# A change to a kernel

A Trainium2 kernel in Tile for eight cores. Each change is traced through the code before it is run; then its result is given, and at the end why.

## The inputs

From the reference program:

~~~python
D_MODEL = 2048
BATCH = 1
SEQ = 256
DEPTH = 2
N_MIXERS = 2
N_A_LAYERS = (DEPTH + 1) // 2
N_B_LAYERS = DEPTH // 2
SWA_HEADS = 32
SWA_KV_HEADS = 4
SWA_HEAD_DIM = D_MODEL // SWA_HEADS
SWA_GROUP = SWA_HEADS // SWA_KV_HEADS
SWA_WINDOW = 128
SWA_BLOCK = SWA_WINDOW
SWA_QKV_COLS = (SWA_HEADS + 2 * SWA_KV_HEADS) * SWA_HEAD_DIM
DIFF_HEADS = 16
DIFF_HEAD_DIM = D_MODEL // (2 * DIFF_HEADS)
DIFF_V_DIM = 2 * DIFF_HEAD_DIM
Q_BLOCK = 128
MEM_LEN = 256
X_HEADS = 4
X_HEAD_DIM = 128
X_WIDTH = X_HEADS * X_HEAD_DIM
D_FF = 5632
CONV_WIDTH = 3
RMS_EPS = 1e-6
NEG_INF = -1e30
kernel_name = "hybrid_swa_sink_diffattn_memxattn_convffn"
_drawn_inputs = setup_float32
def setup_float32(seed: int = 0) -> dict:
    key = jax.random.key(0)
    ks = iter(jax.random.split(key, 32))
    f32 = jnp.float32
    def normal(shape, scale):
        return jax.random.normal(next(ks), shape, f32) * scale
    def gain(shape):
        return 1.0 + normal(shape, 0.02)
    out_scale = (2.0 * DEPTH) ** -0.5
    return {
        "x": normal((BATCH, SEQ, D_MODEL), 1.0),
        "mem": normal((BATCH, MEM_LEN, D_MODEL), 1.0),
        "norm_mix": gain((DEPTH, D_MODEL)),
        "norm_cross": gain((DEPTH, D_MODEL)),
        "norm_mem": gain((DEPTH, D_MODEL)),
        "norm_ffn": gain((DEPTH, D_MODEL)),
        "norm_final": gain((D_MODEL,)),
        "swa_w_qkv": normal((N_A_LAYERS, D_MODEL, SWA_QKV_COLS), D_MODEL ** -0.5),
        "swa_w_o": normal((N_A_LAYERS, SWA_HEADS * SWA_HEAD_DIM, D_MODEL), (SWA_HEADS * SWA_HEAD_DIM) ** -0.5 * out_scale),
        "swa_sinks": normal((N_A_LAYERS, SWA_HEADS), 0.5),
        "diff_w_qkv": normal((N_B_LAYERS, D_MODEL, 3 * D_MODEL), D_MODEL ** -0.5),
        "diff_w_o": normal((N_B_LAYERS, DIFF_HEADS * DIFF_V_DIM, D_MODEL), (DIFF_HEADS * DIFF_V_DIM) ** -0.5 * out_scale),
        "diff_lambda_q1": normal((N_B_LAYERS, DIFF_HEAD_DIM), 0.1),
        "diff_lambda_k1": normal((N_B_LAYERS, DIFF_HEAD_DIM), 0.1),
        "diff_lambda_q2": normal((N_B_LAYERS, DIFF_HEAD_DIM), 0.1),
        "diff_lambda_k2": normal((N_B_LAYERS, DIFF_HEAD_DIM), 0.1),
        "diff_subln": gain((N_B_LAYERS, DIFF_V_DIM)),
        "x_w_q": normal((DEPTH, D_MODEL, X_WIDTH), D_MODEL ** -0.5),
        "x_w_kv": normal((DEPTH, D_MODEL, 2 * X_WIDTH), D_MODEL ** -0.5),
        "x_w_o": normal((DEPTH, X_WIDTH, D_MODEL), X_WIDTH ** -0.5 * out_scale),
        "ffn_w_up": normal((DEPTH, D_MODEL, 2 * D_FF), D_MODEL ** -0.5),
        "ffn_conv_w": normal((DEPTH, CONV_WIDTH, 2 * D_FF), CONV_WIDTH ** -0.5),
        "ffn_conv_b": normal((DEPTH, 2 * D_FF), 0.02),
        "ffn_w_down": normal((DEPTH, D_FF, D_MODEL), D_FF ** -0.5 * out_scale),
    }
def setup_float32(seed=0):
    import zlib
    import numpy as np
    out = dict(_drawn_inputs(seed))
    spreads = {}
    factors = {'norm_mix': 4.917,
     'norm_cross': 8.0,
     'norm_mem': 8.0,
     'norm_ffn': 4.617,
     'norm_final': 2.787,
     'swa_sinks': 3.119,
     'diff_lambda_q2': 8.0,
     'diff_subln': 8.0,
     'ffn_conv_b': 4.715}
    for name, (base, spread) in spreads.items():
        noise = np.random.default_rng([zlib.crc32(name.encode()), seed]).standard_normal(out[name].shape)
        drawn = base * np.exp(spread * noise) if base else spread * noise
        out[name] = __import__('jax').numpy.asarray(drawn.astype(out[name].dtype))
    for name, factor in factors.items():
        out[name] = (out[name] * factor).astype(out[name].dtype)
    return out
def setup_inputs():
    return {k: jnp.asarray(v).astype(jnp.bfloat16) for k, v in setup_float32(0).items()}
~~~

## The kernel

This version passes the check below. Parts that the changes do not touch are left out, as marked.

~~~python
import math
import numpy as np
import concourse.bass as bass
from concourse import mybir
BF = mybir.dt.bfloat16
F32 = mybir.dt.float32
F16 = mybir.dt.float16
ALU = mybir.AluOpType
ACT = mybir.ActivationFunctionType
# ... lines 10 to 15 stand in the diff
LAMBDA_INIT = 0.8 - 0.6 * math.exp(-0.3 * 1)
def input_shard_spec():
    return {
        "swa_w_o": (None, ALL, None),
        "swa_sinks": (None, ALL),
        "diff_w_o": (None, ALL, None),
        "ffn_w_down": (None, ALL, None),
    }
def _distance_tables():
    i = np.arange(128)[:, None].astype(np.float32)
    j = np.arange(128)[None, :].astype(np.float32)
    masked = np.float32(1e30)
    cur = np.where(i >= j, i - j, masked)
    swa_prev = np.where(j > i, i - j + 128, masked)
    full_prev = i - j + 128
    return np.concatenate([swa_prev, cur, full_prev], axis=1).astype(np.float32)
def _slope_table():
    t = np.zeros((8, 8), np.float32)
    for r in range(8):
        for k in range(4):
            t[r, k] = -(2.0 ** (-8.0 * (4 * r + k + 1) / 32))
        for k in range(2):
            t[r, 4 + k] = -(2.0 ** (-8.0 * (2 * r + k + 1) / 16))
    return t
def kernel(tc, ins, outs):
    nc = tc.nc
    from contextlib import ExitStack
    with ExitStack() as es:
        _body(tc, nc, ins, outs[0], es)
def _body(tc, nc, ins, out, es):
    V, S, T, G = nc.vector, nc.scalar, nc.tensor, nc.gpsimd
    const = es.enter_context(tc.sbuf_pool(name="const", bufs=1))
    wp = es.enter_context(tc.sbuf_pool(name="wp", bufs=1))
    wk = es.enter_context(tc.sbuf_pool(name="wk", bufs=2))
# ... lines 50 to 70 stand in the diff
        nc.sync.dma_start(out=t[:], in_=src.rearrange("(a p) n -> p a n", p=128))
        return t
    def w4(src):
        shape = [128, src.shape[0] // 128, src.shape[1]]
        t = wp.tile(shape, BF, name="w4", tag="w4", bufs=WB4)
        nc.sync.dma_start(out=t[:], in_=src.rearrange("(a p) n -> p a n", p=128))
        return t
    dist_d = nc.inline_tensor(_distance_tables(), name="dist_tab")
    slope_d = nc.inline_tensor(_slope_table(), name="slope_tab")
    ident_d = nc.inline_tensor(np.eye(128, dtype=np.float32), name="ident_tab")
    identf = ctile([128, 128], F32, "identf")
    S.dma_start(out=identf[:], in_=ident_d[:, :])
    g_nat = ctile([128, 128], BF, "g_nat")
    for n, key in enumerate(("norm_mix", "norm_cross", "norm_mem", "norm_ffn")):
        S.dma_start(out=g_nat[32 * n:32 * n + 32, :], in_=ins[key][:, :].rearrange("l (a p) -> (l a) p", p=128))
    gf_nat = ctile([16, 128], BF, "gf_nat")
    S.dma_start(out=gf_nat[:], in_=ins["norm_final"][:].rearrange("(a p) -> a p", p=128))
    ident = ctile([128, 128], BF, "ident")
    V.tensor_copy(ident[:], identf[:])
    ones_d = ctile([128, 128], F32, "ones_d")
    V.memset(ones_d[:], 1.0 / 2048)
    ones_v = ctile([128, 128], BF, "ones_v")
    V.memset(ones_v[:], 1.0 / 128)
# ... lines 94 to 100 stand in the diff
    G_MIX, G_CROSS, G_MEM, G_FFN, G_FIN = 0, 2, 4, 6, 8
    wq_src = ins["swa_w_qkv"][0]
    w_q0 = w8(wq_src[:, bass.ds(pid * 256, 256)])
    w_kv0 = wp.tile([128, 16, 128], BF, name="w4", tag="w4", bufs=WB4)
    hp = pid // 2
    nc.sync.dma_start(out=w_kv0[:, :, 0:64], in_=wq_src[:, bass.ds(hp * 64 + 2048, 64)].rearrange("(a p) n -> p a n", p=128))
    nc.sync.dma_start(out=w_kv0[:, :, 64:128], in_=wq_src[:, bass.ds(hp * 64 + 2304, 64)].rearrange("(a p) n -> p a n", p=128))
    dist = ctile([128, 384], F32, "dist")
    S.dma_start(out=dist[:], in_=dist_d[:, :])
    slope = ctile([128, 8], F32, "slope")
    G.dma_start(out=slope[:], in_=slope_d[bass.ds(pidg, 1), :].partition_broadcast(128) if False else slope_d[bass.ds(pidg, 1), :].broadcast_to([128, 8]))
    sinkb16 = ctile([128, 4], BF, "sinkb16")
    G.dma_start(out=sinkb16[:], in_=ins["swa_sinks"][:, :].broadcast_to([128, 4]))
    sinkb = ctile([128, 4], F32, "sinkb")
    V.tensor_copy(sinkb[:], sinkb16[:])
    bm0 = ctile([128, 4, 256], F32, "bm0")
    for k in range(4):
        V.tensor_scalar(bm0[:, k, :], dist[:, 0:256], slope[:, k:k + 1], None, ALU.mult)
    bm1 = ctile([128, 2, 256], F32, "bm1")
    lq = ctile([128, 4, 64], BF, "lq")
    for n, key in enumerate(("diff_lambda_q1", "diff_lambda_k1", "diff_lambda_q2", "diff_lambda_k2")):
        G.dma_start(out=lq[:, n, :], in_=ins[key][:, :].broadcast_to([128, 64]))
    gsub16 = ctile([128, 1], BF, "gsub16")
    G.dma_start(out=gsub16[:], in_=ins["diff_subln"][0, :].rearrange("(p o) -> p o", o=1))
    gsub = ctile([128, 1], F32, "gsub")
    lamv = ctile([128, 4], F32, "lamv")
    cw_nat = ctile([88, 128], BF, "cw_nat")
    for l in range(2):
        b0 = 44 * l
        for kind in range(2):
            base = pidg * 704 + 5632 * kind
            G.dma_start(
                out=cw_nat[b0 + 15 * kind:b0 + 15 * kind + 15, :],
                in_=ins["ffn_conv_w"][l, :, bass.ds(base, 640)].rearrange("k (c p) -> k c p", p=128),
            )
            G.dma_start(
                out=cw_nat[b0 + 30:b0 + 33, 64 * kind:64 * kind + 64],
                in_=ins["ffn_conv_w"][l, :, bass.ds(base + 640, 64)],
            )
            G.dma_start(
                out=cw_nat[b0 + 33 + 5 * kind:b0 + 38 + 5 * kind, :],
                in_=ins["ffn_conv_b"][l, bass.ds(base, 640)].rearrange("(c p) -> c p", p=128),
            )
            G.dma_start(
                out=cw_nat[b0 + 43:b0 + 44, 64 * kind:64 * kind + 64],
                in_=ins["ffn_conv_b"][l:l + 1, bass.ds(base + 640, 64)],
            )
    cw = ctile([128, 88], F32, "cw")
    ag_q = [ctile([128, 8, 256], F16, f"ag_q{X}") for X in range(2)]
    ag_f = ag_q
    a2a_o = [ctile([128, 8, 512], F16, f"a2a_o{X}") for X in range(2)]
    a2a_f = [t[:].rearrange("p r f -> p (r f)")[:, 0:2048].rearrange("p (r f) -> p r f", r=8) for t in a2a_o]
    kvall = [ctile([128, 8, 192], F32, "kvall0"), ctile([128, 8, 256], F16, "kvall1")]
    kall = [kvall[0][:, :, 0:128], kvall[1][:, :, 0:128]]
    vall = [kvall[0][:].bitcast(F16)[:, :, 256:384], kvall[1][:, :, 128:256]]
    evout = [t[:].rearrange("p r f -> p (r f)").bitcast(BF) for t in ag_q]
# ... lines 157 to 164 stand in the diff
    def gather(dst, src, pattern="R p f -> S p R f"):
        sem = cc.sems[used[0]]
        used[0] += 1
        inc = cc.remote_dma_broadcast_einops(dst, src[:], remote_sem=sem, repeat=pattern)
        cc.wait_inc(sem, inc, acquire=[dst])
    def alltoall(dst, src):
        dst = dst[:]
        sem = cc.sems[used[0]]
        used[0] += 1
        inc = cc.remote_dma_broadcast_einops(dst, src[:], remote_sem=sem, rearrange="R p S f -> S p R f")
        cc.wait_inc(sem, inc, acquire=[dst])
    h = [ctile([128, 256], F32, f"h{X}") for X in range(2)]
    def kt(t, a):
        return t[:].rearrange("p r (a t) -> p r a t", a=16)[:, :, a, :]
    def rstd_rows(t):
        junk = wk.tile([128, 2048], BF, name="junk", tag="send")
        ms = wk.tile([128, 1], F32, name="ms", tag="ms")
        S.activation(junk[:], t[:], ACT.Square, accum_out=ms[:])
        ln = wk.tile([128, 1], F32, name="lnr", tag="lnr")
        S.activation(ln[:], ms[:], ACT.Ln, bias=eps[:], scale=1.0 / 2048)
        r = wk.tile([128, 1], F32, name="rr", tag="rr")
        S.activation(r[:], ln[:], ACT.Exp, scale=-0.5)
        return r
    def split_diag(r):
        hi = wk.tile([128, 128], BF, name="dgh", tag="dgh", bufs=1)
        V.tensor_scalar(hi[:], ident[:], r[:], None, ALU.mult)
        lo = wk.tile([128, 128], BF, name="dgl", tag="dgl", bufs=1)
# ... lines 192 to 198 stand in the diff
                T.matmul(ps[:, 128 * k:128 * k + 128], t[:, 128 * a:128 * a + 128], dg[n][:], start=(n == 0), stop=(n == 1))
        return ps[:].rearrange("p (a t) -> p a t", a=4)
    def gained(dst_hi, dst_lo, ps, gi, q):
        g = gT[:, gi, 4 * q:4 * q + 4].unsqueeze(2).broadcast_to([128, 4, 128])
# ... lines 203 to 240 stand in the diff
            V.tensor_tensor(dst, hg[:], rb, ALU.mult)
        else:
            V.tensor_tensor(hg[:], hg[:], rb, ALU.mult)
# ... lines 244 to 261 stand in the diff
                    T.matmul(ps[:, 128 * k:128 * k + 128], lhs(j, a), rhs(j), start=(j == 0), stop=(j == nk - 1))
            d = None if split else send[:].rearrange("p s (a t) -> p a s t", a=16)[:, 4 * q:4 * q + 4]
            src = ps[:].rearrange("p (a s t) -> p a s t", a=4, s=8)
            if split:
                d, dl = [
                    send[:, :, 256 * n:256 * n + 256].rearrange("p s (a t) -> p a s t", a=16)[:, 4 * q:4 * q + 4]
                    for n in range(2)
                ]
                S.copy(d, src)
                V.tensor_tensor(dl, src, d, ALU.subtract)
            elif (q + alt) % 2 == 0:
                V.tensor_copy(d, src)
            else:
                S.copy(d, src)
        alltoall(dst, send)
    kz0 = ctile([128, 2, 256], F32, "kz0")
    v0 = ctile([128, 2, 2, 64], F16, "v0")
    kz1 = ctile([128, 2, 2, 256], F16, "kz1")
# ... lines 280 to 324 stand in the diff
        return qT
# ... lines 326 to 372 stand in the diff
        for m in range(2):
            eng = V.tensor_copy if m == 0 else S.copy
            eng(
# ... lines 376 to 388 stand in the diff
        return qT
# ... lines 390 to 445 stand in the diff
        for a in range(16):
            T.matmul(ps[:, 128:256], memT[l][:, a, :], wv[:, a, :], start=(a == 0), stop=(a == 15))
        if l == 0:
            kv = wk.tile([128, 192], F32, name="kvs0", tag="kvs", bufs=1)
            vd = kv[:].bitcast(F16)[:, 256:384]
        else:
            kv = wk.tile([128, 256], F16, name="kvs1", tag="kvs", bufs=1)
            vd = kv[:, 128:256]
        S.mul(kv[:, 0:128], ps[:, 0:128], 128.0 ** -0.5)
        S.copy(vd, ps[:, 128:256])
        gather(kvall[l][:], kv)
    qz = [[ctile([128, 4, 128], (F32, F16)[l], f"qz{l}{X}") for X in range(2)] for l in range(2)]
    for X in range(2):
        for l in range(2):
            G.memset(qz[l][X][:], 0.0)
    def cross(X, l, wq, wo):
        n = 2 - l
        if l == 0:
# ... lines 464 to 472 stand in the diff
        qd = qz[l][X][:].rearrange("p c n -> p (c n)")
        qd = bass.AP(tensor=qd.tensor, offset=qd.offset, ap=[qd.ap[0], [160, 4], [1, 16]])
        pq = ps[:, 0:128].rearrange("p (c t) -> p c t", c=4)
# ... lines 476 to 510 stand in the diff
    act5 = [ctile([128, 128], F16, f"act5_{X}") for X in range(2)]
    for X in range(2):
        G.memset(act5[X][:], 0.0)
    def ffn(X, l, wg, wu, wd):
        hn = ag_f[X]
        if X == 0:
            uu[l] = wk.tile([128, 11, 258], F16, name="uu", tag="uu", bufs=1)
            G.memset(uu[l][:, :, 0:2], 0.0)
        u = uu[l]
        off = 2 + 128 * X
        b0 = 44 * l
        ab = wk.tile([128, 11, 128], F16, name="ab", tag="ab")
        def wcol(kind, c):
            w = (wg, wu)[kind][c // 2]
            return lambda a: w[:, a, 128 * (c % 2):128 * (c % 2) + (128 if c < 5 else 64)]
        def conv(slot, ps_ap, w_of, bias):
            acc = wk.tile([128, 128], F32, name="acc", tag="acc", bufs=4)
            S.activation(acc[:], ps_ap, ACT.Identity, bias=cw[:, bias:bias + 1], scale=cw[:, w_of(2):w_of(2) + 1])
            V.scalar_tensor_tensor(acc[:], u[:, slot, off - 1:off + 127], cw[:, w_of(1):w_of(1) + 1], acc[:], ALU.mult, ALU.add)
            V.scalar_tensor_tensor(ab[:, slot, :], u[:, slot, off - 2:off + 126], cw[:, w_of(0):w_of(0) + 1], acc[:], ALU.mult, ALU.add)
        def gate(g, n, up, dst):
            gm = wk.tile([128, 3, 128], F16, name="gm", tag="gm")
            e = wk.tile([128, 3, 128], F32, name="ge", tag="ge", bufs=1)
            p = g.shape[0]
# ... lines 535 to 539 left out
            V.tensor_tensor(dst, g, up, ALU.mult)
            V.tensor_tensor(dst, dst, gmv, ALU.mult)
        act = wk.tile([128, 5, 128], F16, name="act", tag="act")
        for c in range(6):
            ps = psum("pf")
            if c < 5:
                for kind in range(2):
                    w = wcol(kind, c)
                    for a in range(16):
                        T.matmul(ps[:, 128 * kind:128 * kind + 128], w(a), kt(hn, a), start=(a == 0), stop=(a == 15))
                S.copy(u[:, c:c + 6:5, off:off + 128], ps[:, 0:256].rearrange("p (k t) -> p k t", k=2))
                for kind in range(2):
                    conv(5 * kind + c, ps[:, 128 * kind:128 * kind + 128], lambda k, kind=kind: b0 + 15 * kind + 5 * k + c, b0 + 33 + 5 * kind + c)
            else:
                wmix = wmix_of(wg, wu)
                for a in range(16):
                    T.matmul(ps[:, 0:128], wmix(a), kt(hn, a), start=(a == 0), stop=(a == 15))
                S.copy(u[:, 10, off:off + 128], ps[:, 0:128])
                conv(10, ps[:, 0:128], lambda k: b0 + 30 + k, b0 + 43)
            if c == 2:
                gate(ab[:, 0:3, :], 3, ab[:, 5:8, :], act[:, 0:3, :])
# ... lines 561 to 567 stand in the diff
            X, lambda j, a: wd[j][:, 0, 128 * a:128 * a + 128],
            lambda j: act[:, j, :] if j < 5 else act5[X][:], 6, a2a_f[X], X, "pf",
        )
    def wmix_of(wg, wu):
        w = wg[2]
        return lambda a: w[:, a, 128:256]
    def load_ffn(l):
        src = ins["ffn_w_up"][l]
        wg, wu = [], []
        for n in range(3):
            for kind, lst in ((0, wg), (1, wu)):
                base = 5632 * kind + 256 * n
                if n < 2:
                    lst.append(w8(src[:, bass.ds(pid * 704 + base, 256)]))
                else:
                    t = wp.tile([128, 16, 256], BF, name="w8", tag="w8", bufs=WB8)
                    if kind == 0:
                        nc.sync.dma_start(out=t[:, :, 0:192], in_=src[:, bass.ds(pid * 704 + base, 192)].rearrange("(a p) n -> p a n", p=128))
                        lst.append(t)
                    else:
                        nc.sync.dma_start(out=t[:, :, 0:128], in_=src[:, bass.ds(pid * 704 + base, 128)].rearrange("(a p) n -> p a n", p=128))
                        nc.sync.dma_start(out=wg[2][:, :, 192:256], in_=src[:, bass.ds(pid * 704 + base + 128, 64)].rearrange("(a p) n -> p a n", p=128))
                        lst.append(t)
        wd = []
        for c in range(6):
            t = wp.tile([128, 1, 2048], BF, name="w4", tag="w4", bufs=WB4)
            if c < 5:
                nc.sync.dma_start(out=t[:, 0, :], in_=ins["ffn_w_down"][l, 128 * c:128 * c + 128, :])
            else:
                G.memset(t[64:128, 0, :], 0.0)
                nc.sync.dma_start(out=t[0:64, 0, :], in_=ins["ffn_w_down"][l, 640:704, :])
            wd.append(t)
        return wg, wu, wd
# ... lines 601 to 645 stand in the diff
    for k in range(2):
        V.tensor_scalar(bm1[:, k, 0:128], dist[:, 256:384], slope[:, 4 + k:5 + k], None, ALU.mult)
        V.tensor_scalar(bm1[:, k, 128:256], dist[:, 128:256], slope[:, 4 + k:5 + k], None, ALU.mult)
    V.tensor_scalar(gsub[:], gsub16[:], 1.0 - LAMBDA_INIT, None, ALU.mult)
    lp = ctile([128, 2, 64], F32, "lp")
    for n in range(2):
        V.tensor_tensor(lp[:, n, :], lq[:, 2 * n, :], lq[:, 2 * n + 1, :], ALU.mult)
    ls = ctile([128, 2], F32, "ls")
    V.tensor_reduce(ls[:], lp[:], AX.X, ALU.add)
    le = ctile([128, 2], F32, "le")
    S.activation(le[:], ls[:], ACT.Exp)
    V.memset(lamv[:], 1.0)
    for k in (1, 3):
        V.tensor_tensor(lamv[:, k:k + 1], le[:, 1:2], le[:, 0:1], ALU.subtract)
        V.tensor_scalar(lamv[:, k:k + 1], lamv[:, k:k + 1], -LAMBDA_INIT, None, ALU.add)
# ... lines 661 to 676 stand in the diff
    after_ffn(0, 1)
    after_ffn(1, 1)
~~~

## The check

Each version is built for the chip and then run in the instruction-level simulator with its race detector on. The run must end, and the outputs must be finite and agree with the reference within bounds. A version can fail by a data race, a semaphore race, a deadlock, NaN or inf, wrong values, a read of memory that it has not written, or a refusal by the build. The simulator fills memory that was never written with NaN and refuses most reads of bytes that still belong to an earlier tile. Tile gives a tile its slot at its first write; tiles of one tag take their slots in the order in which the code first writes them, while other ready work may be reordered; a deadlock over slots is found when the kernel is built.

## Change 1, to the kernel above

~~~diff
--- before.py
+++ after.py
@@ -10,6 +10,7 @@
 AX = mybir.AxisListType
 WB8 = 6
 WB4 = 7
+SHARED_SLOT = {'o32': 'hg', 'qT0': 'qT', 'oT0': 'oT', 'mine': 'hnc', 'y': 'hnc', 'kvT': 'vT', 'cP': 'P', 'cPT': 'PT', 'cD': 'D', 'sq': 'vT'}
 GROUPS = [list(range(8))]
 ALL = ("core_a", "core_b", "hbm")
 EPS = 1e-6
@@ -50,21 +51,21 @@
     pp = es.enter_context(tc.psum_pool(name="pp", bufs=8))
     def ctile(shape, dt, name):
         return const.tile(shape, dt, name=name)
-    def psum(tag="ps"):
-        return pp.tile([128, 512], F32, name=tag, tag=tag, bufs={"ps": 5, "pf": 3}[tag])
+    def wt(shape, dt, name, X):
+        tag = SHARED_SLOT.get(name, name)
+        return wk.tile(shape, dt, name=f"{name}{X}", tag=f"{tag}{X}", bufs=1)
+    def psum(tag):
+        return pp.tile([128, 512], F32, name=tag, tag=tag, bufs={"p0": 3, "p1": 3, "pf": 2}[tag])
     S.preload_act_table_set("natural_log_exp_and_others")
     pid = nc.sync.partition_id()
     pidg = nc.gpsimd.partition_id()
-    xt = []
+    xs = wp.tile([32, 2048], BF, name="xsh", tag="w4", bufs=WB4)
     for X in range(2):
-        t = wp.tile([128, 2048], BF, name="xt", tag="w4", bufs=WB4)
-        nc.sync.dma_start(out=t[:], in_=ins["x"][0, X * 128:(X + 1) * 128, :])
-        xt.append(t)
-    xs = []
-    for X in range(2):
-        t = wp.tile([16, 2048], BF, name="xsh", tag="w4", bufs=WB4)
-        nc.sync.dma_start(out=t[:], in_=ins["x"][0, bass.ds(pid * 16 + X * 128, 16), :])
-        xs.append(t)
+        nc.sync.dma_start(out=xs[16 * X:16 * X + 16, :], in_=ins["x"][0, bass.ds(pid * 16 + X * 128, 16), :])
+    mt = wp.tile([128, 2048], BF, name="mt", tag="w4", bufs=WB4)
+    nc.sync.dma_start(out=mt[:], in_=ins["mem"][0, bass.ds((pid % 2) * 128, 128), :])
+    mem_lo = wp.tile([128, 16, 128], F16, name="mlo", tag="w4", bufs=WB4)
+    hn0 = [wp.tile([128, 8, 512], F16, name=f"hn0_{X}", tag="w8", bufs=WB8) for X in range(2)]
     def w8(src):
         shape = [128, src.shape[0] // 128, src.shape[1]]
         t = wp.tile(shape, BF, name="w8", tag="w8", bufs=WB8)
@@ -94,7 +95,7 @@
     eps = ctile([128, 1], F32, "eps")
     V.memset(eps[:], EPS)
     gT = ctile([128, 9, 16], F32, "gT")
-    ps = psum()
+    ps = psum("pf")
     T.matmul(ps[:, 0:128], g_nat[:], ident[:], start=True, stop=True)
     T.matmul(ps[:, 128:144], gf_nat[:], ident[0:16, 0:16], start=True, stop=True)
     V.tensor_copy(gT[:].rearrange("p n a -> p (n a)"), ps[:, 0:144])
@@ -157,8 +158,8 @@
     cc = es.enter_context(
         tc.collective(
             replica_groups=GROUPS,
-            shared_outs=[t[:] for t in (*ag_q, *a2a_o, *kvall)],
-            sems=18,
+            shared_outs=[t[:] for t in (*hn0, *ag_q, *a2a_o, *kvall)],
+            sems=20,
         )
     )
     used = [0]
@@ -192,7 +193,7 @@
         V.scalar_tensor_tensor(lo[:], ident[:], r[:], hi[:], ALU.mult, ALU.subtract)
         return hi, lo
     def transposed_scaled(t, dg, q):
-        ps = psum()
+        ps = psum("pf")
         for k in range(4):
             a = 4 * q + k
             for n in range(2):
@@ -203,38 +204,37 @@
         if dst_lo is None:
             V.tensor_tensor(dst_hi[:, 4 * q:4 * q + 4, :], ps, g, ALU.mult)
             return
-        t32 = wk.tile([128, 4, 128], F32, name="t32", tag="t32", bufs=1)
+        t32 = wk.tile([128, 4, 128], F32, name="t32", tag="ge", bufs=1)
         V.tensor_tensor(t32[:], ps, g, ALU.mult)
         S.copy(dst_hi[:, 4 * q:4 * q + 4, :], t32[:])
         V.tensor_tensor(dst_lo[:, 4 * q:4 * q + 4, :], t32[:], dst_hi[:, 4 * q:4 * q + 4, :], ALU.subtract)
-    hn0 = [None, None]
+    def init_resid():
+        ps = psum("p0")
+        for a in range(16):
+            T.matmul(ps[:, 32 * a:32 * a + 32], xs[:, 128 * a:128 * a + 128], ident[0:32, 0:32], start=True, stop=True)
+        for X in range(2):
+            eng = V.tensor_copy if X == 0 else S.copy
+            eng(h[X][:].rearrange("p (a t) -> p a t", a=16), ps[:].rearrange("p (a x t) -> p x a t", a=16, x=2)[:, X])
     def init_half(X):
-        dg = split_diag(rstd_rows(xt[X]))
-        lo = wp.tile([128, 16, 128], F16, name="hlo", tag="w4", bufs=WB4)
-        hi = ag_q[X][:].rearrange("p r f -> p (r f)").rearrange("p (a t) -> p a t", a=16)
-        for q in range(4):
-            gained(hi, lo, transposed_scaled(xt[X], dg, q), G_MIX, q)
-        hn0[X] = (hi, lo)
-    def init_resid(X):
-        ps = psum()
-        for a in range(16):
-            T.matmul(ps[:, 16 * a:16 * a + 16], xs[X][:, 128 * a:128 * a + 128], ident[0:16, 0:16], start=True, stop=True)
-        V.tensor_copy(h[X][:], ps[:, 0:256])
+        both = wt([128, 2, 256], F16, "hnc", X)
+        hi, lo = [both[:, n].rearrange("p (a t) -> p a t", a=16) for n in range(2)]
+        norm_local(X, G_MIX, hi, lo)
+        gather(hn0[X][:], both[:].rearrange("p n f -> p (n f)"))
     def norm_local(X, gi, dst, lo=None):
-        sq = wk.tile([128, 256], F32, name="sqf", tag="ln2", bufs=1)
+        sq = wt([128, 256], F32, "ln2", X)
         S.activation(sq[:], h[X][:], ACT.Square)
-        red = wk.tile([128, 16], F32, name="red", tag="red")
+        red = wt([128, 16], F32, "red", X)
         V.tensor_reduce(red[:], sq[:].rearrange("p (a t) -> p t a", a=16), AX.X, ALU.add)
-        ps = psum()
+        ps = psum(f"p{X}")
         T.matmul(ps[:, 0:16], ones_d[:], red[:], start=True, stop=True)
-        hg = wk.tile([128, 16, 16], F32, name="hg", tag="hg", bufs=1)
+        hg = wt([128, 16, 16], F32, "hg", X)
         V.tensor_tensor(
             hg[:], h[X][:].rearrange("p (a t) -> p a t", a=16),
             gT[:, gi, :].unsqueeze(2).broadcast_to([128, 16, 16]), ALU.mult,
         )
-        ln = wk.tile([128, 16], F32, name="lnl", tag="lnl")
+        ln = wt([128, 16], F32, "lnl", X)
         S.activation(ln[:], ps[:, 0:16], ACT.Ln, bias=eps[:])
-        r = wk.tile([128, 16], F32, name="rl", tag="rl")
+        r = wt([128, 16], F32, "rl", X)
         S.activation(r[:], ln[:], ACT.Exp, scale=-0.5)
         rb = r[:].unsqueeze(1).broadcast_to([128, 16, 16])
         if lo is None:
@@ -244,18 +244,18 @@
             S.copy(dst, hg[:])
             V.tensor_tensor(lo, hg[:], dst, ALU.subtract)
     def add_received(X, buf, n=1):
-        ps = psum()
+        ps = psum(f"p{X}")
         for r in range(8):
             for k in range(n):
                 T.matmul(ps[:, 0:256], ident[:], buf[:, r, 256 * k:256 * k + 256], start=(r == 0 and k == 0), stop=(r == 7 and k == n - 1))
         V.tensor_tensor(h[X][:], h[X][:], ps[:, 0:256], ALU.add)
-    def project_out(X, lhs, rhs, nk, dst, alt, tag="ps", split=False):
+    def project_out(X, lhs, rhs, nk, dst, alt, tag=None, split=False):
         if split:
             send = wk.tile([128, 8, 512], F16, name="send8", tag="send8", bufs=1)
         else:
             send = wk.tile([128, 8, 256], F16, name="send", tag="send")
         for q in range(4):
-            ps = psum(tag)
+            ps = psum(tag or f"p{X}")
             for k in range(4):
                 a = 4 * q + k
                 for j in range(nk):
@@ -280,45 +280,45 @@
     v1 = ctile([128, 2, 256], F16, "v1")
     G.memset(kz0[:], 0.0)
     G.memset(kz1[:], 0.0)
-    def softmax_heads(sc, kn, sink):
-        mx = wk.tile([128, 4], F32, name="mx", tag="mx")
+    def softmax_heads(X, sc, kn, sink):
+        mx = wt([128, 4], F32, "mx", X)
         V.tensor_reduce(mx[:], sc, AX.X, ALU.max)
         if sink:
             V.tensor_tensor(mx[:], mx[:], sinkb[:], ALU.max)
-        nm = wk.tile([128, 4], F32, name="nm", tag="nm")
+        nm = wt([128, 4], F32, "nm", X)
         V.tensor_scalar(nm[:], mx[:], -1.0, None, ALU.mult)
-        P = wk.tile([128, 4, 256], F16, name="P", tag="P")
-        sums = wk.tile([128, 4], F32, name="sums", tag="sums")
+        P = wt([128, 4, kn], F16, "P", X)
+        sums = wt([128, 4], F32, "sums", X)
         for k in range(4):
             S.activation(P[:, k, 0:kn], sc[:, k, :], ACT.Exp, bias=nm[:, k:k + 1], accum_out=sums[:, k:k + 1])
         if sink:
-            se = wk.tile([128, 4], F32, name="se", tag="se")
+            se = wt([128, 4], F32, "se", X)
             V.tensor_tensor(se[:], sinkb[:], nm[:], ALU.add)
             S.activation(se[:], se[:], ACT.Exp)
             V.tensor_tensor(sums[:], sums[:], se[:], ALU.add)
-        r = wk.tile([128, 4], F32, name="rs", tag="rs")
+        r = wt([128, 4], F32, "rs", X)
         V.reciprocal(r[:], sums[:])
         return P, r
-    def diags(r):
-        D = wk.tile([128, 4, 128], F16, name="D", tag="D", bufs=1)
+    def diags(X, r):
+        D = wt([128, 4, 128], F16, "D", X)
         for k in range(4):
             V.tensor_scalar(D[:, k, :], ident[:], r[:, k:k + 1], None, ALU.mult)
         return D
     def qkv0(X):
-        hn = hn0[X]
-        ps = psum()
+        hn = [hn0[X][:, :, 256 * n:256 * n + 256].rearrange("p r (a t) -> p a r t", a=16) for n in range(2)]
+        ps = psum(f"p{X}")
         for j in range(3):
             for a in range(16):
                 for n in range(2):
                     w = w_q0[:, a, 128 * j:128 * j + 128] if j < 2 else w_kv0[:, a, :]
-                    T.matmul(ps[:, 128 * j:128 * j + 128], w, hn[n][:, a, :], start=(a == 0 and n == 0), stop=(a == 15 and n == 1))
-        qT = wk.tile([128, 2, 128], F32, name="qT0", tag="qT0")
+                    T.matmul(ps[:, 128 * j:128 * j + 128], w, hn[n][:, a], start=(a == 0 and n == 0), stop=(a == 15 and n == 1))
+        qT = wt([128, 2, 128], F32, "qT0", X)
         S.mul(qT[:].rearrange("p j t -> p (j t)"), ps[:, 0:256], 0.125)
         V.tensor_copy(kz0[0:64, 0, 128 * X:128 * X + 128], ps[0:64, 256:384])
         V.tensor_copy(kz0[64:128, 1, 128 * X:128 * X + 128], ps[0:64, 256:384])
-        kvT = wk.tile([128, 128], F32, name="kvT", tag="kvT", bufs=1)
+        kvT = wt([128, 128], F32, "kvT", X)
         S.copy(kvT[:], ps[:, 256:384])
-        ps = psum()
+        ps = psum(f"p{X}")
         T.matmul(ps[:, 0:128], kvT[:], identf[:], start=True, stop=True)
         S.copy(v0[:, X, 0, :], ps[:, 64:128])
         V.tensor_tensor(v0[:, X, 1, :], ps[:, 64:128], v0[:, X, 0, :], ALU.subtract)
@@ -326,47 +326,47 @@
     def attn0(X, qT, wo):
         kn = 128 * (X + 1)
         lo = 128 * (1 - X)
-        sc = wk.tile([128, 4, 256], F32, name="sc", tag="sc", bufs=1)
-        for j in range(2):
-            ps = psum()
+        sc = wt([128, 4, kn], F32, "sc", X)
+        for j in range(2):
+            ps = psum(f"p{X}")
             for i in range(2):
                 T.matmul(ps[:, kn * i:kn * i + kn], qT[:, j, :], kz0[:, i, 0:kn], start=True, stop=True)
             V.tensor_tensor(
                 sc[:, 2 * j:2 * j + 2, 0:kn], ps[:, 0:2 * kn].rearrange("p (i k) -> p i k", i=2),
                 bm0[:, 2 * j:2 * j + 2, lo:256], ALU.add,
             )
-        P, r = softmax_heads(sc[:, :, 0:kn], kn, True)
-        PT = wk.tile([128, 2, 4, 128], F16, name="PT", tag="PT")
+        P, r = softmax_heads(X, sc[:, :, 0:kn], kn, True)
+        PT = wt([128, X + 1, 4, 128], F16, "PT", X)
         for b in range(X + 1):
-            ps = psum()
+            ps = psum(f"p{X}")
             for k in range(4):
                 T.matmul(ps[:, 128 * k:128 * k + 128], P[:, k, 128 * b:128 * b + 128], ident[:], start=True, stop=True)
             eng = V.tensor_copy if b == 0 else S.copy
             eng(PT[:, b].rearrange("p k t -> p (k t)"), ps[:])
-        ps = psum()
+        ps = psum(f"p{X}")
         for k in range(4):
             for b in range(X + 1):
                 for n in range(2):
                     T.matmul(ps[:, 64 * k:64 * k + 64], PT[:, b, k, :], v0[:, b, n, :], start=(b == 0 and n == 0), stop=(b == X and n == 1))
-        o = wk.tile([128, 4, 64], F32, name="o32", tag="o32", bufs=1)
+        o = wt([128, 4, 64], F32, "o32", X)
         V.tensor_tensor(o[:], ps[:, 0:256].rearrange("p (k c) -> p k c", k=4), r[:].unsqueeze(2).broadcast_to([128, 4, 64]), ALU.mult)
-        ps = psum()
+        ps = psum(f"p{X}")
         of = o[:].rearrange("p k c -> p (k c)")
         for j in range(2):
             T.matmul(ps[:, 128 * j:128 * j + 128], of[:, 128 * j:128 * j + 128], identf[:], start=True, stop=True)
-        oT = wk.tile([128, 4, 128], F16, name="oT0", tag="oT0", bufs=1)
+        oT = wt([128, 4, 128], F16, "oT0", X)
         S.copy(oT[:, 0:2].rearrange("p j t -> p (j t)"), ps[:, 0:256])
         V.tensor_tensor(oT[:, 2:4].rearrange("p j t -> p (j t)"), ps[:, 0:256], oT[:, 0:2].rearrange("p j t -> p (j t)"), ALU.subtract)
         project_out(X, lambda j, a: wo[j % 2][:, 0, 128 * a:128 * a + 128], lambda j: oT[:, j, :], 4, a2a_o[X], X, split=True)
     def qkv1(X, wq, wkk, wv):
         hn = ag_q[X]
-        qT = wk.tile([128, 2, 128], F16, name="qT", tag="qT")
-        ps = psum()
+        qT = wt([128, 2, 128], F16, "qT", X)
+        ps = psum(f"p{X}")
         for j in range(2):
             for a in range(16):
                 T.matmul(ps[:, 128 * j:128 * j + 128], wq[:, a, 128 * j:128 * j + 128], kt(hn, a), start=(a == 0), stop=(a == 15))
         S.mul(qT[:].rearrange("p j t -> p (j t)"), ps[:, 0:256], 0.125)
-        ps = psum()
+        ps = psum(f"p{X}")
         for j in range(2):
             for a in range(16):
                 T.matmul(ps[:, 128 * j:128 * j + 128], wkk[:, a, 128 * j:128 * j + 128], kt(hn, a), start=(a == 0), stop=(a == 15))
@@ -376,13 +376,13 @@
                 kz1[64 * m:64 * m + 64, :, m, 128 * X:128 * X + 128],
                 ps[64 * m:64 * m + 64, 0:256].rearrange("p (j t) -> p j t", j=2),
             )
-        ps = psum()
+        ps = psum(f"p{X}")
         for j in range(2):
             for a in range(16):
                 T.matmul(ps[:, 128 * j:128 * j + 128], wv[:, a, 128 * j:128 * j + 128], kt(hn, a), start=(a == 0), stop=(a == 15))
-        vT = wk.tile([128, 256], F16, name="vT", tag="vT")
+        vT = wt([128, 256], F16, "vT", X)
         S.copy(vT[:], ps[:, 0:256])
-        ps = psum()
+        ps = psum(f"p{X}")
         for j in range(2):
             T.matmul(ps[:, 128 * j:128 * j + 128], vT[:, 128 * j:128 * j + 128], ident[:], start=True, stop=True)
         V.tensor_copy(v1[:, X, :], ps[:, 0:256])
@@ -390,56 +390,51 @@
     def attn1(X, qT, wo):
         kn = 128 * (X + 1)
         lo = 128 * (1 - X)
-        sc = wk.tile([128, 4, 256], F32, name="sc", tag="sc", bufs=1)
-        for j in range(2):
-            ps = psum()
+        sc = wt([128, 4, kn], F32, "sc", X)
+        for j in range(2):
+            ps = psum(f"p{X}")
             for m in range(2):
                 T.matmul(ps[:, kn * m:kn * m + kn], qT[:, j, :], kz1[:, j, m, 0:kn], start=True, stop=True)
             V.tensor_tensor(
                 sc[:, 2 * j:2 * j + 2, 0:kn], ps[:, 0:2 * kn].rearrange("p (i k) -> p i k", i=2),
                 bm1[:, j, lo:256].unsqueeze(1).broadcast_to([128, 2, kn]), ALU.add,
             )
-        P, r = softmax_heads(sc[:, :, 0:kn], kn, False)
+        P, r = softmax_heads(X, sc[:, :, 0:kn], kn, False)
         V.tensor_tensor(r[:], r[:], lamv[:], ALU.mult)
-        D = diags(r)
-        AT = wk.tile([128, 2, 4, 128], F16, name="PT", tag="PT")
+        D = diags(X, r)
+        AT = wt([128, X + 1, 4, 128], F16, "PT", X)
         for b in range(X + 1):
-            ps = psum()
+            ps = psum(f"p{X}")
             for j in range(2):
                 for m in range(2):
                     T.matmul(ps[:, 128 * j:128 * j + 128], P[:, 2 * j + m, 128 * b:128 * b + 128], D[:, 2 * j + m, :], start=(m == 0), stop=(m == 1))
             eng = V.tensor_copy if b == 0 else S.copy
             eng(AT[:, b, 0:2].rearrange("p k t -> p (k t)"), ps[:, 0:256])
-        po = psum()
+        po = psum(f"p{X}")
         for j in range(2):
             for b in range(X + 1):
                 T.matmul(po[:, 128 * j:128 * j + 128], v1[:, b, 128 * j:128 * j + 128], AT[:, b, j, :], start=(b == 0), stop=(b == X))
-        sq = wk.tile([128, 256], BF, name="sq", tag="sq", bufs=1)
+        sq = wt([128, 256], BF, "sq", X)
         S.activation(sq[:], po[:, 0:256], ACT.Square)
-        pn = psum()
+        pn = psum(f"p{X}")
         T.matmul(pn[:, 0:256], ones_v[:], sq[:], start=True, stop=True)
-        ln = wk.tile([128, 256], F32, name="ln2", tag="ln2", bufs=1)
+        ln = wt([128, 256], F32, "ln2", X)
         S.activation(ln[:], pn[:, 0:256], ACT.Ln, bias=eps[:])
         S.activation(ln[:], ln[:], ACT.Exp, scale=-0.5)
-        oT = wk.tile([128, 2, 128], F16, name="oT", tag="oT")
+        oT = wt([128, 2, 128], F16, "oT", X)
         V.scalar_tensor_tensor(oT[:].rearrange("p j t -> p (j t)"), po[:, 0:256], gsub[:], ln[:], ALU.mult, ALU.mult)
         project_out(X, lambda j, a: wo[j][:, 0, 128 * a:128 * a + 128], lambda j: oT[:, j, :], 2, a2a_f[X], X)
-    mt = wp.tile([128, 2048], BF, name="mt", tag="w4", bufs=WB4)
-    def mem_prepare():
-        nc.sync.dma_start(out=mt[:], in_=ins["mem"][0, bass.ds((pid % 2) * 128, 128), :])
-    memT2 = wk.tile([128, 2, 16, 128], F16, name="memT2", tag="uu", bufs=1)
+    memT2 = wt([128, 2, 16, 128], F16, "uu", X)
     memT = [memT2[:, l] for l in range(2)]
     def mem_norm():
         dg = split_diag(rstd_rows(mt))
-        lo = wk.tile([128, 16, 128], F16, name="mlo", tag="send8", bufs=1)
         for q in range(4):
             ps = transposed_scaled(mt, dg, q)
-            gained(memT[0], lo, ps, G_MEM, q)
+            gained(memT[0], mem_lo, ps, G_MEM, q)
             gained(memT[1], None, ps, G_MEM + 1, q)
-        return lo
-    def mem_kv(l, wkk, wv, lo):
-        parts = [memT[l], lo][:2 - l]
-        ps = psum()
+    def mem_kv(l, wkk, wv):
+        parts = [memT[l], mem_lo][:2 - l]
+        ps = psum("pf")
         for a in range(16):
             for n, m in enumerate(parts):
                 T.matmul(ps[:, 0:128], wkk[:, a, :], m[:, a, :], start=(a == 0 and n == 0), stop=(a == 15 and n == 1 - l))
@@ -464,9 +459,9 @@
             add_received(X, a2a_o[X], 2)
         else:
             add_received(X, a2a_f[X])
-        hn = wk.tile([128, 16, 32], F16, name="hnc", tag="hnc")
+        hn = wt([128, 16, 32], F16, "hnc", X)
         norm_local(X, G_CROSS + l, hn[:, :, 0:16], hn[:, :, 16:32] if l == 0 else None)
-        ps = psum()
+        ps = psum(f"p{X}")
         for c in range(4):
             for a in range(16):
                 T.matmul(ps[:, 32 * c:32 * c + 16 * n], wq[a // 8][:, a % 8, 128 * c:128 * c + 128], hn[:, a, 0:16 * n], start=(a == 0), stop=(a == 15))
@@ -476,35 +471,35 @@
         V.tensor_copy(qd, pq[:, :, 0:16])
         if l == 0:
             V.tensor_tensor(qd, qd, pq[:, :, 16:32], ALU.add)
-        ps = psum()
+        ps = psum(f"p{X}")
         for c in range(4):
             T.matmul(ps[:, 0:256], qz[l][X][:, c, :], kall[l][:, 2 * c:2 * c + 2, :], start=(c == 0), stop=(c == 3))
-        mx = wk.tile([128, 1], F32, name="cmx", tag="cmx")
+        mx = wt([128, 1], F32, "cmx", X)
         V.tensor_reduce(mx[:], ps[:, 0:256], AX.X, ALU.max, negate=True)
-        P = wk.tile([128, 256], F16, name="cP", tag="cP")
-        sm = wk.tile([128, 1], F32, name="csm", tag="csm")
+        P = wt([128, 256], F16, "cP", X)
+        sm = wt([128, 1], F32, "csm", X)
         S.activation(P[:], ps[:, 0:256], ACT.Exp, bias=mx[:], accum_out=sm[:])
-        r = wk.tile([128, 1], F32, name="crs", tag="crs")
+        r = wt([128, 1], F32, "crs", X)
         V.reciprocal(r[:], sm[:])
-        D = wk.tile([128, 128], F16, name="cD", tag="cD")
+        D = wt([128, 128], F16, "cD", X)
         V.tensor_scalar(D[:], ident[:], r[:], None, ALU.mult)
-        ps = psum()
+        ps = psum(f"p{X}")
         for b in range(2):
             T.matmul(ps[:, 128 * b:128 * b + 128], P[:, 128 * b:128 * b + 128], D[:], start=True, stop=True)
-        PT = wk.tile([128, 2, 128], F16, name="cPT", tag="cPT")
+        PT = wt([128, 2, 128], F16, "cPT", X)
         V.tensor_copy(PT[:].rearrange("p b t -> p (b t)"), ps[:, 0:256])
-        ps = psum()
+        ps = psum(f"p{X}")
         for c in range(4):
             for b in range(2):
                 T.matmul(ps[:, 16 * c:16 * c + 16], vall[l][:, 2 * c + b, :], PT[:, b, 32 * c:32 * c + 16], start=(b == 0), stop=(b == 1))
-        oT = wk.tile([128, 4, 16], F16, name="coT", tag="coT")
+        oT = wt([128, 4, 16], F16, "coT", X)
         S.copy(oT[:].rearrange("p c t -> p (c t)"), ps[:, 0:64])
-        ps = psum()
+        ps = psum(f"p{X}")
         for a in range(16):
             for c in range(4):
                 T.matmul(ps[:, 16 * a:16 * a + 16], wo[c][:, 0, 128 * a:128 * a + 128], oT[:, c, :], start=(c == 0), stop=(c == 3))
         V.tensor_tensor(h[X][:], h[X][:], ps[:, 0:256], ALU.add)
-        mine = wk.tile([128, 256], F16, name="mine", tag="mine")
+        mine = wt([128, 256], F16, "mine", X)
         norm_local(X, G_FFN + l, mine[:].rearrange("p (a t) -> p a t", a=16))
         gather(ag_f[X][:], mine)
     uu = [None, None]
@@ -561,7 +556,7 @@
             elif c == 4:
                 gate(ab[:, 3:5, :], 2, ab[:, 8:10, :], act[:, 3:5, :])
             elif c == 5:
-                up5 = wk.tile([64, 1, 128], F16, name="up5", tag="up5")
+                up5 = wk.tile([64, 1, 128], F16, name="up5", tag="up5", bufs=1)
                 S.copy(up5[:, 0, :], ab[64:128, 10, :])
                 gate(ab[0:64, 10:11, :], 1, up5[:], act5[X][0:64].unsqueeze(1))
         project_out(
@@ -601,45 +596,47 @@
     def after_ffn(X, l):
         add_received(X, a2a_f[X])
         if l == 0:
-            mine = wk.tile([128, 256], F16, name="mine", tag="mine")
+            mine = wt([128, 256], F16, "mine", X)
             norm_local(X, G_MIX + 1, mine[:].rearrange("p (a t) -> p a t", a=16))
             gather(ag_q[X][:], mine)
         else:
-            y = wk.tile([128, 16, 16], F16, name="y", tag="y")
+            y = wt([128, 16, 16], F16, "y", X)
             norm_local(X, G_FIN, y[:])
             ys = wk.tile([16, 2048], BF, name="ys", tag="send")
             for q in range(4):
-                ps = psum()
+                ps = psum(f"p{X}")
                 for k in range(4):
                     T.matmul(ps[0:16, 128 * k:128 * k + 128], y[:, 4 * q + k, :], ident[:], start=True, stop=True)
                 eng = V.tensor_copy if q % 2 == 0 else S.copy
                 eng(ys[:, 512 * q:512 * q + 512], ps[0:16, :])
             gather(evout[X], ys, "R p f -> S (R p) f")
             nc.sync.dma_start(out=out[0, 128 * X:128 * X + 128, :], in_=evout[X])
+    def load_xkv(l):
+        return [w4(ins["x_w_kv"][l, :, bass.ds(hp * 128 + 512 * n, 128)]) for n in range(2)]
+    def load_xq(l):
+        return [w8(ins["x_w_q"][l, 1024 * n:1024 * n + 1024, :]) for n in range(2)]
+    def load_xo(l):
+        return [w4(ins["x_w_o"][l, 128 * c:128 * c + 128, :]) for c in range(4)]
+    init_resid()
     init_half(0)
+    init_half(1)
+    wkv0 = load_xkv(0)
+    w_o0 = [w4(ins["swa_w_o"][0, 128 * j:128 * j + 128, :]) for j in range(2)]
+    w_xq0 = load_xq(0)
+    w_xo0 = load_xo(0)
+    wkv1 = load_xkv(1)
+    mem_norm()
     qT_a = qkv0(0)
-    init_half(1)
-    w_o0 = [w4(ins["swa_w_o"][0, 128 * j:128 * j + 128, :]) for j in range(2)]
-    mem_prepare()
-    wkv = []
-    for l in range(2):
-        wkv.append([w4(ins["x_w_kv"][l, :, bass.ds(hp * 128 + 512 * n, 128)]) for n in range(2)])
-        if l == 0:
-            w_xq0 = [w8(ins["x_w_q"][0, 1024 * n:1024 * n + 1024, :]) for n in range(2)]
-            w_xo0 = [w4(ins["x_w_o"][0, 128 * c:128 * c + 128, :]) for c in range(4)]
-    init_resid(0)
-    init_resid(1)
     attn0(0, qT_a, w_o0)
     qT_b = qkv0(1)
-    mem_lo = mem_norm()
-    mem_kv(0, *wkv[0], mem_lo)
-    mem_kv(1, *wkv[1], mem_lo)
+    mem_kv(0, *wkv0)
     attn0(1, qT_b, w_o0)
-    ps = psum()
+    cross(0, 0, w_xq0, w_xo0)
+    mem_kv(1, *wkv1)
+    ps = psum("pf")
     T.matmul(ps[:, 0:88], cw_nat[:], ident[0:88, 0:88], start=True, stop=True)
     V.tensor_copy(cw[:], ps[:, 0:88])
     ffn0_w = load_ffn(0)
-    cross(0, 0, w_xq0, w_xo0)
     cross(1, 0, w_xq0, w_xo0)
     ffn(0, 0, *ffn0_w)
     ffn(1, 0, *ffn0_w)
@@ -661,16 +658,16 @@
     wd_src = ins["diff_w_qkv"][0]
     w1 = [w8(wd_src[:, bass.ds(pid * 256 + 2048 * n, 256)]) for n in range(3)]
     w_o1 = [w4(ins["diff_w_o"][0, 128 * j:128 * j + 128, :]) for j in range(2)]
-    w_xq1 = [w8(ins["x_w_q"][1, 1024 * n:1024 * n + 1024, :]) for n in range(2)]
-    w_xo1 = [w4(ins["x_w_o"][1, 128 * c:128 * c + 128, :]) for c in range(4)]
+    w_xq1 = load_xq(1)
+    w_xo1 = load_xo(1)
+    ffn1_w = load_ffn(1)
     after_ffn(0, 0)
     qT_a = qkv1(0, *w1)
     attn1(0, qT_a, w_o1)
-    ffn1_w = load_ffn(1)
-    cross(0, 1, w_xq1, w_xo1)
     after_ffn(1, 0)
     qT_b = qkv1(1, *w1)
     attn1(1, qT_b, w_o1)
+    cross(0, 1, w_xq1, w_xo1)
     cross(1, 1, w_xq1, w_xo1)
     ffn(0, 1, *ffn1_w)
     ffn(1, 1, *ffn1_w)
~~~

### Trace

1. Hunk by hunk.
- `SHARED_SLOT`, `wt`: per-half tags `name0`/`name1`, bufs=1, some names folded together.
- `psum`: tags p0/p1/pf with 3+3+2 banks.
- `xt` goes. `xs` becomes one [32, 2048] tile on w4. `mt` and `mem_lo` also take tag w4; two `hn0` tiles take w8.
- Collective: `hn0` joins `shared_outs`; sems go 18 to 20.
- `t32` moves to tag "ge". `init_resid` does both halves; `init_half` normalises locally and gathers.
- norm, softmax, attention and cross move their tiles to `wt`; PSUM tags change.
- `memT2` uses `wt(..., "uu", X)`; `mem_lo` leaves send8.
- `up5` gets bufs=1.
- Loads, `mem_norm`, `mem_kv`, `cross` and `load_ffn` are reordered.

2. PSUM: 3+3+2 = 8 banks of [128, 512] F32, 2 KiB each, which is the whole of PSUM. `attn1` holds `po` on p{X}, then takes `pn`; two live out of three. `project_out` uses one bank per q. No bank shortage there.

3. `init_resid`: for a = 0, columns 0:32; a = 15, columns 480:512, the bank end. The operands are `xs[:, ...]` with K=32 and `ident[0:32, 0:32]`. Column 32a+16x+t is read back by "p (a x t) -> p x a t", so `h[0]` receives t from rows 0..15 and `h[1]` from rows 16..31. Both DMAs into `xs` fill rows 0:16 and 16:32, so every row has a writer. Indices agree.

4. `init_half`: `both` is [128, 2, 256] F16, hi and lo viewed as [128, 16, 16]. The gather pattern "R p f -> S p R f" puts f=512 per core, matching `hn0[X]` [128, 8, 512]. `qkv0` slices 256n:256n+256, giving [p, a, 8, 16] per a: 128 tokens in order r, t. Consistent with 16 tokens per core. `norm_local` reads `gT` and `h[X]`, both written earlier.

5. Semaphores: all-to-alls are attn0 2, ffn 4, attn1 2 = 8. Gathers are init 2, mem_kv 2, cross 4, after_ffn(l=0) 2, output 2 = 12. The sum is 20, and `sems=20`. Each use takes its own semaphore, so none is shared.

6. `memT2` names `X` at body level. Is it defined? The loop `for X in range(2):` loading `xs` runs in `_body`, leaving X = 1; the name resolves and the tag is "uu1". The ffn tile has tag "uu", so the two no longer share; this costs 8192 bytes per partition.

7. Space, bytes per partition, small tiles rounded to 32.
- const: identity, gain, ones and eps/gT tiles 2656; dist, slope, sinks 1632; bm0+bm1 6144; lq, gsub, lamv 608; cw_nat, cw 608; ag_q 8192; a2a_o 16384; kvall 10240; h 2048; kz0, v0, kz1, v1 5632; qz 6144; act5, lp, ls, le 1088. Sum 61376.
- wp: 6×8192 + 7×4096 = 77824.
- wk unsplit: send 8192, row stats 192, dgh+dgl 512, ge 2048, send8 8192, uu1 8192, uu 5696, kvs 768, ab 5632, acc 2048, gm 1536, act 2560, up5 256. Sum 45824.
- wk split: half 0 11328; half 1 15424 (P, sc and PT are larger). Sum 26752.
- Total 211776. The Trainium skill's SBUF page gives about 208 KiB usable, 212992. It fits by about 1,200 bytes; the left-out lines 535 to 539 are not counted.

8. w8 slots, six: first writes in code order are w_q0, hn0_0, hn0_1, w_xq0[0], w_xq0[1]: five. `load_ffn(0)` adds six more, each awaiting releases by `qkv0`, and later by `cross` for the two w_xq0 tiles; those do not read the ffn weights. No cycle from w8.

9. w4 slots, seven. Does the order of first writes allow everything? `mem_lo` is created early by `wp.tile(...)`, but its slot comes at its first write, the lo `tensor_tensor` inside `gained`, called from `mem_norm()`. Code order of first writes:
1 xs, 2 mt, 3 w_kv0, 4-5 wkv0, 6-7 w_o0, 8-11 w_xo0, 12-13 wkv1, 14 mem_lo.
The lines are `wkv0 = load_xkv(0)`, `w_o0 = ...`, `w_xo0 = load_xo(0)`, `wkv1 = load_xkv(1)` and only then `mem_norm()`. Tiles 1-7 fill all slots.

10. Run the releases by hand.
- Tile 8 takes xs's slot after `init_resid`.
- Tile 9 can take w_kv0's slot once `qkv0(0)` and `qkv0(1)` have run; they need `hn0`, not mem. Other ready work may be reordered, so this can happen.
- Tiles 10 and 11 can take the w_o0 slots once `attn0(0)` and `attn0(1)` are done; these use send8 and p0/p1, not mem.
- Tile 12 (wkv1[0]) needs a fifth release. Live now: mt, wkv0[0], wkv0[1], w_xo0[0..3]: exactly seven.

11. Can any of these seven be released without tile 14?
- wkv0 is read by `mem_kv(0, *wkv0)`, whose parts are `[memT[0], mem_lo]`: needs mem_lo.
- w_xo0 is read at the end of `cross(0, 0, ...)` and `cross(1, 0, ...)`, which read `kall[0]` and `vall[0]`, gathered by `mem_kv(0)`: needs mem_lo.
- mt is read until the q = 3 transposes. Could these finish before mem_lo is written? At q = 0, `t32` (tag "ge", bufs=1) is held until `V.tensor_tensor(dst_lo[...], t32[:], ...)`, which is the write into mem_lo. At q = 1, t32 cannot get the slot, so the q = 1 bank of "pf" is not read out. q = 2 may use the freed q = 0 bank; q = 3 needs a third bank, and pf has two. mt stays live.

12. So wkv1[0] waits for a slot from mt, wkv0 or w_xo0; all three wait for mem_lo; mem_lo, behind wkv1 in its tag's order, waits for wkv1. That is a closed cycle. Reordering of other tags' work has already been granted in step 10 and does not help.

13. Remaining places. `up5` with bufs=1 is used once per ffn call and is released by `gate`. In layer 1, w_o1 and w_xo1 take six w4 slots and the first wd the seventh; the other wd tiles wait on releases by `attn1` and `cross`, which do not need them. No second cycle is seen.

14. Weighing: values, indices, semaphores and PSUM counts hold; space is tight but sums below the limit. The slot cycle on w4 occurs on every schedule that keeps the tag's first-write order, and is met while the kernel is being built. The forecast is a deadlock over w4 slots; the residual doubt is the narrow space margin.

Verdict before the run: it deadlocks (chance of passing: 10 in 100).

### Result

The version deadlocked.

~~~text
concourse.bass_interp.DeadlockException: Deadlock detected!
Tile t32_330 (needed by I-331, InstTensorTensor from kernel.py::208) is waiting for a slot of tag 'ge' of pool 'wk' (bufs=1); all of that tag's slots are held by t32_316.
Tile pf_349 (needed by I-350, InstMatmult from kernel.py::200) is waiting for a slot of tag 'pf' (without tag= or offset=, a tile's tag is its name) of pool 'pp' (bufs=2); all of that tag's slots are held by pf_321, pf_335.
Tile uu_3057 (needed by I-3058, InstMemset from kernel.py::513) is waiting for a slot of tag 'uu' (without tag= or offset=, a tile's tag is its name) of pool 'wk' (bufs=1); all of that tag's slots are held by uu_1396.
Tile w4_292 (needed by I-293, InstDMACopy from kernel.py::77) is waiting for a slot of tag 'w4' (without tag= or offset=, a tile's tag is its name) of pool 'wp' (bufs=7); all of that tag's slots are held by mt_114, w4_272, w4_274, w4_284, w4_286, w4_288, w4_290.
If the tiles on a line above must be live at the same time, raise bufs= for their tag or give some of them another tag.
Core 0, ins I-295, InstDMACopy from kernel.py::77 deadlocked waiting for instruction I-293, InstDMACopy from kernel.py::77 to start in instruction I-295
Core 0, ins I-319, InstTensorTensor from kernel.py::210 deadlocked waiting for instruction I-295, InstDMACopy from kernel.py::77 to start in instruction I-319
Core 0, ins I-332, InstTensorCopy from kernel.py::209 deadlocked waiting for instruction I-331, InstTensorTensor from kernel.py::208 to complete in instruction I-332
Core 0, ins I-333, InstTensorTensor from kernel.py::210 deadlocked waiting for instruction I-331, InstTensorTensor from kernel.py::208 to complete in instruction I-333
Core 0, ins I-333, InstTensorTensor from kernel.py::210 deadlocked waiting for instruction I-332, InstTensorCopy from kernel.py::209 to complete in instruction I-333
[cut]
~~~

## Trying a fix

Steps 9 to 12 found this. w4_292 is wkv1[0]; mt_114, w4_272/274 (wkv0) and w4_284 to w4_290 (w_xo0) hold all seven slots; I-319, the first mem_lo write, follows I-295. mem_lo must also precede w_xo0: otherwise its twelfth place meets the same seven.

~~~diff
--- before.py
+++ after.py
@@ -623,8 +623,8 @@
     wkv0 = load_xkv(0)
     w_o0 = [w4(ins["swa_w_o"][0, 128 * j:128 * j + 128, :]) for j in range(2)]
+    mem_norm()
     w_xq0 = load_xq(0)
     w_xo0 = load_xo(0)
     wkv1 = load_xkv(1)
-    mem_norm()
     qT_a = qkv0(0)
     attn0(0, qT_a, w_o0)
~~~

mem_lo becomes the eighth w4 tile and needs only the slot of xs. Then w_kv0, both w_o0 tiles and mt free four slots for w_xo0, and mem_kv(0) frees wkv0 for wkv1. The uu line should go too, since layer 1 stood behind the cycle. Tile sizes and semaphores stay as they were. The risk is a fault behind the deadlock: the new gathers have not yet run. Chance of passing: 77 in 100.

The patched version passed the check.

The run confirms that the reordered call ends the deadlock and the wait for a uu slot with it, and that the new gathers and the space hold in this check; it was not run on a chip. The patch cures the fault for the check and keeps the change. The first try's "mem_lo must also precede w_xo0" is slightly too strong: eleventh place, before the last w_xo0 tile, would do, but `load_xo(0)` loads all four. The last w_xo0 load now waits for mt. No other place needs mending.

## Why change 1 failed

The deciding rule, given under "The check", is that a tile gets its slot at its first write and that tiles of one tag are first written in code order. The early `wp.tile` call for `mem_lo` therefore reserves nothing. Its place is set by the `dst_lo` subtract in `gained`, reached only from `mem_norm()`.

Before the change this tile had tag "send8", outside the order of the w4 loads, so no weight load stood in front of it in its tag's order.

On a chip. The build stops while the instructions are being ordered, so no program exists and nothing reaches a chip.

The trace in hindsight. The forecast was right and by the true cause: steps 9 to 12 decided it.

Step 8 is false where `load_ffn(0)` "adds six more, each awaiting releases": five of the six w8 slots are taken, so one of those tiles finds a free slot and five wait. No cycle follows from that, as it concluded.

Step 6 misstates a cost: 8192 bytes is the size of the separate tag "uu1". A shared slot has the size of its larger tile, so no longer sharing adds only the 5696 bytes of the ffn's `uu`. The sum in step 7 counts both tags rightly.

The other numbers recount: 20 semaphores, 14 w4 tiles up to and including mem_lo, 61376 + 77824 + 45824 + 26752 = 211776 bytes, about 1,200 below the about 208 KiB usable.

The space sum did not count the left-out lines. The patched version adds no tile and passes, which settles that doubt for the build. Step 13 named no second cycle, and the run showed none.

To carry over. When a tile moves to a tag that other tiles use, prefetched weights for example, list that tag's tiles by first write, not by `tile()` call, and check that enough earlier holders can be released without the moved tile.
